# A change to a kernel

A Trainium2 kernel in Tile. Each change is traced through the code before it is run; then its result is given, and at the end why.

## The inputs

From the reference program:

~~~python
D_MODEL = 1024
BATCH = 1
SEQ = 512
DEPTH = 2
N_MIXERS = 2
N_SSD_LAYERS = (DEPTH + 1) // 2
N_HGRN_LAYERS = DEPTH // 2
SSD_EXPAND = 2
SSD_D_INNER = SSD_EXPAND * D_MODEL
SSD_HEAD_DIM = 64
SSD_N_HEADS = SSD_D_INNER // SSD_HEAD_DIM
SSD_N_GROUPS = 4
SSD_HEADS_PER_GROUP = SSD_N_HEADS // SSD_N_GROUPS
SSD_D_STATE = 128
SSD_CONV_WIDTH = 4
SSD_CHUNK = 128
SSD_BC_DIM = SSD_N_GROUPS * SSD_D_STATE
SSD_CONV_DIM = SSD_D_INNER + 2 * SSD_BC_DIM
SSD_IN_DIM = SSD_D_INNER + SSD_CONV_DIM + SSD_N_HEADS
HGRN_EXPAND = 128
HGRN_N_HEADS = D_MODEL // HGRN_EXPAND
HGRN_HEAD_V = D_MODEL // HGRN_N_HEADS
HGRN_CHUNK = 64
HGRN_IN_DIM = 4 * D_MODEL
D_FF = 4 * D_MODEL
PLE_DIM = 256
DEEPNORM_ALPHA = (2.0 * DEPTH) ** 0.25
DEEPNORM_BETA = (8.0 * DEPTH) ** -0.25
LN_EPS = 1e-5
RMS_EPS = 1e-5
kernel_name = "hybrid_ssd_hgrn2_deepnorm_trunk"
~~~

The reference program's inputs, by name, type and shape:

~~~text
x: float32 [1, 512, 1024]
p: float32 [2, 1, 512, 256]
ssd_w_in: float32 [1, 1024, 5152]
ssd_conv_w: float32 [1, 4, 3072]
ssd_conv_b: float32 [1, 3072]
ssd_dt_bias: float32 [1, 32]
ssd_a_log: float32 [1, 32]
ssd_d: float32 [1, 32]
ssd_norm_w: float32 [1, 2048]
ssd_w_out: float32 [1, 2048, 1024]
hgrn_w_in: float32 [1, 1024, 4096]
hgrn_lower_bounds: float32 [1, 1024]
hgrn_norm_w: float32 [1, 128]
hgrn_w_out: float32 [1, 1024, 1024]
ln_g: float32 [2, 2, 1024]
ln_b: float32 [2, 2, 1024]
mlp_w1: float32 [2, 1024, 4096]
mlp_w2: float32 [2, 4096, 1024]
ple_w_proj: float32 [2, 256, 1024]
ple_w_gate: float32 [2, 1024, 1024]
~~~

## The kernel

This version passes the check below. Parts that the changes do not touch are left out, as marked.

~~~python
from contextlib import ExitStack, nullcontext
import numpy as np
import concourse.bass as bass
from concourse import mybir
from concourse._compat import with_exitstack
F32 = mybir.dt.float32
F32R = mybir.dt.float32r
U8 = mybir.dt.uint8
AF = mybir.ActivationFunctionType
ALU = mybir.AluOpType
PSUM = bass.MemoryType.PSUM
P = 128
T = 512
NCH = 4
D = 1024
DI = 2048
NG = 4
FF = 4096
PLE = 256
ALPHA = 4.0 ** 0.25
EPS = 1e-5
LEAD = 100
RAWS = 3
FIRST = 1000
SOON = 40
TURN = 200
PERIODS = ("TTTTTTTT",) + 2 * ("TTQTQTQTQTQTQTQ",) + ("TTTQTQTQTQTQTQQ", "QQQQQQQ")
SUMS = (60, 300, 300, 300)
JOBS = "q0 q1 v0 q2 q3 g0 q4 q5 v1 q6 q7 g1 o".split()
LEADIN = 6.0
GAPS = (6.0, 12.0, 9.0, 9.0), (11.0, 10.0, 10.0, 10.0), (12.0, 11.0, 11.0, 11.0), (10.0, 9.0, 5.0, 4.0), (4.0, 4.0, 5.0, 0.0)
CONSTS = dict(ident=P, triu=P, eps=1, convw=96, convb=24, dskip=16, snw=16, dtc=2, hlb=8, hnw=1)
@with_exitstack
def trunk(ctx: ExitStack, tc, a):
    nc = tc.nc
    pool = lambda name, bufs, **kw: ctx.enter_context(tc.tile_pool(name=name, bufs=bufs, **kw))
    cpool = pool("consts", 1)
    raws = pool("raws", RAWS)
    whip = pool("whip", 6)
# ... lines 40 to 49 left out
    def nm(s):
        uid[0] += 1
        return f"{s}_{uid[0]}"
    def mk(p, shape, tag, dt=F32, **kw):
        return p.tile(list(shape), dt, tag=tag, name=nm(tag), **kw)
    def f32(t):
        return t.bitcast(F32)
    two = dict(cv=2, cm=2)
    mlp = dict(r=8, blk=2, sg=2)
    bufs = dict(ssd=dict(two, xs=4, sz=4, xdt=2, ecs=2, ss=2), mlp0=mlp, hgrn=dict(qx=2, f=2, k=4, qo=2, qt=4, xc=2, gg=2, tot=4, sc=2, scd=2, btok=2), mlp1=mlp)
    phase = []
    def begin(name):
        if phase:
            phase[1].__exit__(None, None, None)
            phase.clear()
        phase.append(tc.tile_pool(name=name, bufs=1, reuse_waits="tile"))
        phase.append(phase[0].__enter__())
        phase.reverse()
        phase.append(bufs[name])
        if name != "ssd":
            nc.gpsimd.memset(tmp("pad", [P, 32]), 0.0)
    def tmp(tag, shape, dt=F32):
        return mk(phase[0], shape, tag, dt, bufs=phase[2].get(tag, 1))
    def bank(p, tag):
        return mk(p, [P, T], tag)
    def bc(ap, axis, n):
        v = ap.unsqueeze(axis)
        shape = list(v.shape)
        shape[axis] = n
        return v.to_broadcast(shape)
    def behind(ins):
        return nullcontext() if ins is None else tc.issue_after(ins.ins)
    def unit(src, lead=LEAD):
        n = src.shape[1]
        with tc.high_priority(offset=lead):
            raw = mk(raws, [P, 1024], "raw")
            nc.sync.dma_start(raw[:, :n], src)
        return split(raw[:, :n], lead)
    def split(f, lead=LEAD):
        n = f.shape[1]
        with tc.high_priority(offset=lead):
            hi = mk(whip, [P, 1024], "whi", F32R)
            nc.scalar.copy(hi[:, :n], f)
            lo = mk(wlop, [P, 1024], "wlo", F32R)
            nc.vector.tensor_sub(lo[:, :n], f, f32(hi[:, :n]))
        return hi, lo
    def mm3(out, sh, sl, mh, ml, start, stop, **kw):
        nc.tensor.matmul(out, sh, mh, start=start, stop=False, **kw)
        nc.tensor.matmul(out, sh, ml, start=False, stop=False, **kw)
        marks["pe"] = nc.tensor.matmul(out, sl, mh, start=False, stop=stop, **kw)
    class Split:
        def __init__(self, n):
            self.hi = [mk(b8, [P, 4, T], "b8", F32R) for _ in range((n + 3) // 4)]
            self.lo = [mk(b8, [P, 4, T], "b8", F32R) for _ in range((n + 3) // 4)]
        def h(self, k, sl=slice(0, T)):
            return self.hi[k // 4][:, k % 4, sl]
        def l(self, k, sl=slice(0, T)):
            return self.lo[k // 4][:, k % 4, sl]
    def project(src, xs, ps, m=P, tok=slice(0, T), hook=None, turn=None):
        hi, lo = src
        for k in range(8):
            c = slice(k * m, (k + 1) * m)
            mm3(ps[:m, tok], hi[:, c], lo[:, c], xs.h(k, tok), xs.l(k, tok), k == 0, k == 7)
            if k == hook:
                turn()
    begin("ssd")
    acc = mk(accp, [P, NCH, D], "acc")
    zero = tmp("y", [P, P])
    with tc.high_priority(offset=FIRST + 100):
        nc.vector.memset(zero, 0.0)
        rest = bank(psm, "pm")
        for i in range(8):
            nc.tensor.matmul(rest[:, 0:P], zero, zero, start=True, stop=True)
    x_s = Split(8)
    early = [(mk(whip, [P, 4, 256], "whi", F32R), mk(wlop, [P, 4, 256], "wlo", F32R)) for _ in range(2)]
    with tc.high_priority(offset=FIRST):
        slots = [acc[:, k, 0:768] for k in range(4)]
        slots += [mk(w4, [P, 2, T], "ab"[k % 2]).rearrange("p a t -> p (a t)")[:, 0:768] for k in range(4)]
        for k in range(8):
            nc.sync.dma_start(slots[k], a["xw"][k])
            if k == 3:
                dtw = mk(raws, [P, 1024], "raw")
                nc.sync.dma_start(dtw[:, :256], a["wdt"])
        for k in range(8):
            hi, lo = (v[:, k % 4, :] for v in early[k // 4])
            x, w = slots[k][:, 0:T], slots[k][:, T:768]
            nc.scalar.copy(x_s.h(k), x)
            if k == 0:
                nc.vector.tensor_copy(hi, w)
            else:
                nc.scalar.copy(hi, w)
            nc.vector.tensor_sub(lo, w, f32(hi))
            nc.vector.tensor_sub(x_s.l(k), x, f32(x_s.h(k)))
    cst = mk(cpool, [P, sum(CONSTS.values())], "cst")
    nc.sync.dma_start(cst, a["cst"])
    cols, at = {}, 0
    for name, n in CONSTS.items():
        cols[name] = cst[:, at : at + n]
        at += n
    ident, triu, eps = cols["ident"], cols["triu"], cols["eps"]
    convw = cols["convw"].rearrange("p (i k) -> p i k", k=4)
    convb, dskip, snw, hlb, hnw = (cols[n] for n in ("convb", "dskip", "snw", "hlb", "hnw"))
    dtc = cols["dtc"]
    ones_l = tmp("cm", [P, P])
    nc.gpsimd.memset(ones_l, 1.0)
    ones_s = mk(cpool, [P, 64], "ones_s")
    nc.gpsimd.memset(ones_s, 1.0 / 512)
    def ln_params(i):
        g = mk(w4, [P, D], "a")
        b = mk(w4, [P, D], "b")
        nc.sync.dma_start(g, a["ln"][2 * i : 2 * i + 1, :].to_broadcast([P, D]))
        nc.sync.dma_start(b, a["ln"][2 * i + 1 : 2 * i + 2, :].to_broadcast([P, D]))
        return g, b
    def layer_norm(c, gb, sums, junk):
        src = acc[:, c, :]
        mv = mk(sm, [P, 2], "lnmv")
        sd = mk(sm, [P, 1], "lnsd")
        nc.vector.tensor_scalar(mv[:, 0:1], sums[:, c, 0:1], sums[:, c, 1:2], -1.0 / D, ALU.add, ALU.mult)
        sq = mk(sm, [P, 2], "lnsq")
        for h in range(2):
            nc.scalar.activation(
                junk(), src[:, h * 512 : (h + 1) * 512], AF.Square, bias=mv[:, 0:1], accum_out=sq[:, h : h + 1]
            )
        nc.vector.tensor_add(mv[:, 1:2], sq[:, 0:1], sq[:, 1:2])
        nc.scalar.activation(sd, mv[:, 1:2], AF.Sqrt, scale=1.0 / D, bias=eps)
        rs = mk(sm, [P, 1], "lnrs")
        nc.vector.reciprocal(rs, sd)
        nc.vector.scalar_tensor_tensor(src, src, mv[:, 0:1], gb[0], ALU.add, ALU.mult)
        return nc.vector.scalar_tensor_tensor(src, src, rs, gb[1], ALU.mult, ALU.add)
    def transpose_split(src, dst, c):
        sl = slice(c * P, (c + 1) * P)
        pts = bank(pst, "pt"), bank(psm, "pm")
        for q, pt in enumerate(pts):
            for j in range(4):
                k = 4 * q + j
                nc.tensor.transpose(pt[:, j * P : (j + 1) * P], src[:, k * P : (k + 1) * P], ident)
        for q, pt in enumerate(pts):
            v = pt.rearrange("p (j t) -> p j t", j=4)
            h = dst.hi[q][:, :, sl]
            with tc.high_priority(offset=TURN):
                nc.scalar.copy(h, v)
                low = nc.vector.tensor_sub(dst.lo[q][:, :, sl], v, f32(h))
        return low
    def out_part(units, n, xs, c, h, first, scale, last=False, sums=None):
        sl = slice(c * P, (c + 1) * P)
        ps = bank(psj, "pj")
        for k in range(n):
            hi, lo = units[k // 2]
            ks = slice((k % 2) * 512, (k % 2 + 1) * 512)
            mm3(ps, xs.h(k, sl), xs.l(k, sl), hi[:, ks], lo[:, ks], k == 0, k == n - 1)
        d = acc[:, c, h * 512 : (h + 1) * 512]
        with tc.high_priority(offset=SOON if last else 0):
            if scale is not None:
                got = None if sums is None else sums[:, c, h : h + 1]
                nc.vector.scalar_tensor_tensor(d, ps, scale[:, c : c + 1], d, ALU.mult, ALU.add, accum_out=got)
            elif sums is not None:
                nc.vector.tensor_tensor_reduce(d, ps, d, 1.0, 0.0, ALU.add, ALU.add, sums[:, c, h : h + 1])
            elif first:
                nc.vector.scalar_tensor_tensor(d, d, ALPHA, ps, ALU.mult, ALU.add)
            else:
                nc.vector.tensor_add(d, ps, d)
    def out_project(w, xs, first, after=None, turned=None, sums=None, scale=None, spread=False):
        if after is not None:
            units = [unit(w[i]) for i in range(4)]
            for c in range(NCH):
                for h in range(2):
                    out_part(units[2 * h : 2 * h + 2], 4, xs, c, h, first, scale, True, sums)
                    if spread and c > 1 and h == 0:
                        with behind(marks["pe"]):
                            turned(c - 2)
                after(c)
                if not spread:
                    turned(c)
        else:
            for h in range(2):
                units = [unit(w[2 * h + i]) for i in range(2)]
                for c in range(NCH):
                    out_part(units, 4, xs, c, h, first, scale)
    def norm(i, junk=lambda: tmp("sg", [P, T])):
        gb = ln_params(i)
        h_s = Split(8)
        sums = mk(sm, [P, NCH, 2], "lnsum")
        def chunk(c):
            with tc.high_priority(offset=SOON if c < 2 or i % 2 == 0 else 0):
                marks["norm", i] = layer_norm(c, gb, sums, junk)
        def turned(c):
            marks["turned", i] = transpose_split(acc[:, c, :], h_s, c)
        return h_s, chunk, turned, sums
    def norm_blocks(i):
# ... lines 239 to 243 left out
        def chunk(c):
            with tc.high_priority(offset=SOON if c < 2 else 0):
                layer_norm(c, gb, sums, lambda: tmp("sg", [P, T]))
        def put(name, cs, f):
            hi, lo = blk[name][:, 0, :, cs], blk[name][:, 1, :, cs]
            nc.scalar.copy(hi, f)
            nc.vector.tensor_sub(lo, f, f32(hi))
        def turned(c):
# ... lines 252 to 254 left out
            for q, pt in enumerate(pts):
                for j in range(4):
                    k = 4 * q + j
                    nc.tensor.transpose(pt[:, j * P : (j + 1) * P], src[:, k * P : (k + 1) * P], ident)
            v = [pt.rearrange("p (j t) -> p j t", j=4) for pt in pts]
            a11, a12 = keep[:, 0, :, cs], keep[:, 1, :, cs]
# ... lines 261 to 279 left out
            def rest():
                put("s1", cs, s1)
                nc.vector.tensor_sub(a12, a12, a11)
                put("s4", cs, a12)
# ... lines 284 to 288 left out
        def put(name, f):
            hi, lo = blk[name][:, 0, ks, :], blk[name][:, 1, ks, :]
            nc.scalar.copy(hi, f)
            nc.vector.tensor_sub(lo, f, f32(hi))
# ... lines 293 to 303 left out
    def weight_sums(w, lead):
        t = [[None, None] for _ in range(4)]
        def load(i, u, src):
            t[i][u] = tmp("r", [P, 1024])
            nc.sync.dma_start(t[i][u], src)
# ... lines 309 to 352 left out
    def ready(dst, n):
        us = []
        for u in range(2):
            with tc.high_priority(offset=LEAD):
                hi = mk(whip, [P, 1024], "whi", F32R)
                nc.sync.dma_start(f32(hi), dst[n, u, 0])
                lo = mk(wlop, [P, 1024], "wlo", F32R)
                nc.sync.dma_start(f32(lo), dst[n, u, 1])
            us.append((hi, lo))
        return us
    def block_product(w, blk, lead, first, after=None, sums=None):
        with behind(marks.pop(("turned", 0), None) if first else None):
            t1, t2, t3, t4 = weight_sums(w, lead)
        seen = set() if first else {(i, j) for i in range(2) for j in range(2)}
        banks = {}
        def product(x, f, name, start, i, j):
# ... lines 369 to 372 left out
            for c in range(2):
                ps = banks[name][c]
                sl = slice(c * P, (c + 1) * P)
                for k in range(4):
                    hi, lo = us[k // 2]
                    ks = slice((k % 2) * 512, (k % 2 + 1) * 512)
                    w_ = hi[:, ks], lo[:, ks]
                    mm3(ps, t[:, 0, k, sl], t[:, 1, k, sl], *w_, start and k == 0, k == 3, skip_group_check=True)
                d = acc[:, 2 - 2 * i + c, j * 512 : (j + 1) * 512]
                with tc.high_priority(offset=SOON if after else 0):
                    if after and f in (w[1][0], t1, t4, w[1][1]):
                        marks["acc"] = nc.vector.tensor_tensor_reduce(
                            d, ps, d, 1.0, 0.0, ALU.add, ALU.add, sums[:, 2 - 2 * i + c, j : j + 1]
                        )
                    elif (i, j) in seen:
                        marks["acc"] = nc.vector.tensor_add(d, ps, d)
                    else:
                        marks["acc"] = nc.vector.scalar_tensor_tensor(d, d, ALPHA, ps, ALU.mult, ALU.add)
            seen.add((i, j))
        p1 = lambda: product("a11", w[0][0], "x", True, 0, 0)
        p2 = lambda: product("a12", w[1][0], "z", True, 0, 0)
        p6 = lambda: product("s2", t2, "x", False, 1, 0)
        p7 = lambda: product("s3", t3, "y", True, 1, 1)
        p5 = lambda: product("s1", t1, "x", False, 1, 1)
        p4 = lambda: product("a22", t4, "y", False, 1, 0)
# ... lines 398 to 405 left out
    def mlp_and_gate(layer, h_s, last, turns=()):
        w1, w2 = a[f"w1_{layer}"], a[f"w2_{layer}"]
        blocks = {}
        def hidden(g):
# ... lines 410 to 414 left out
            for p in range(2):
                tiles = [4 * (2 * g + r) + 2 * p + i for r in range(2) for i in range(2)]
                us = []
                if g == p == 0:
                    for i, m in enumerate(tiles[: 3 if turns else 4]):
                        us.append((unit(w1[m]), bank(psj, "pj")))
                        hook = lambda: None
                        if turns and i != 1:
                            def hook():
                                with behind(marks["pe"]):
                                    turns[i // 2]()
                        project(us[-1][0], h_s, us[-1][1], tok=slice(0, 256), hook=(7, 0, 3, 0)[i], turn=hook)
                zs = []
                for r in range(2):
                    z = mk(w4, [P, 2, T], "ab"[r])
                    for i in range(2):
# ... lines 431 to 433 left out
                        else:
                            ps = bank(psj, "pj")
                            with behind(marks["norm", 0] if (layer, g) == (0, 0) and not (p and r) else None):
                                u = unit(w1[tiles[2 * r + i]])
                            project(u, h_s, ps)
# ... lines 439 to 448 left out
        for g, period in enumerate(PERIODS):
# ... lines 450 to 462 left out
            for n, op in enumerate(period):
                next(tiles if op == "T" else products)
                if 0 < g < 4 and (op == "Q" or n == 1):
                    next(ahead, None)
                if g == 4:
                    for _ in ahead:
                        pass
        x_n = None if last else Split(8)
        late = []
        def turn(h, c):
            sl = slice(c * P, (c + 1) * P)
            pt = bank(psm, "pm") if c % 2 else bank(pst, "pt")
            for j in range(4):
                nc.tensor.transpose(pt[:, j * P : (j + 1) * P], acc[:, c, h * 512 + j * P : h * 512 + (j + 1) * P], ident)
            v = pt.rearrange("p (j t) -> p j t", j=4)
            hh = x_n.hi[h][:, :, sl]
            nc.scalar.copy(hh, v)
            nc.vector.tensor_sub(x_n.lo[h][:, :, sl], v, f32(hh))
        pus, pps, held = {}, {}, {}
        def proj(c, h, parts=1, turn=None):
            if h not in pus:
                pus[h] = unit(a[f"wp_{layer}"][h])
# ... lines 485 to 496 left out
        def product(x, f, c, ps, start, hook=()):
            cs = slice(c * P, (c + 1) * P)
            for k in range(4):
                hi, lo = f[k // 2]
                ks = slice((k % 2) * 512, (k % 2 + 1) * 512)
                mm3(ps, blk[x][:, 0, k, cs], blk[x][:, 1, k, cs], hi[:, ks], lo[:, ks], start and k == 0, k == 3, skip_group_check=True)
                for at in hook:
                    if (c, k) == at[:2]:
                        with behind(marks["pe"]):
                            turned(at[2])
        def finish(c, h, sg):
# ... lines 508 to 512 left out
            for i, part in enumerate(pp):
                cs = slice(i * n, (i + 1) * n)
                d = acc[:, c, h * 512 + i * n : h * 512 + (i + 1) * n]
                nc.vector.tensor_mul(sg[:, cs], part, sg[:, cs])
                (nc.vector if i == len(pp) - 1 else nc.gpsimd).tensor_add(d, sg[:, cs], d)
                if last:
                    nc.sync.dma_start(a["out"][c * P : (c + 1) * P, h * 512 + i * n : h * 512 + (i + 1) * n], d)
# ... lines 520 to 526 left out
        for c in range(2):
            product("a11", f, c, xb[c], True)
            held[c] = tmp("sg", [P, T])
            nc.scalar.copy(held[c], xb[c])
        f = [unit(v) for v in wb[1][0]]
        for c in range(2):
            z = bank(psj, "pj")
            product("a12", f, c, z, True, ((1, 0, 2), (1, 3, 3)))
            sg = held[c]
            with tc.high_priority(offset=TURN):
# ... lines 537 to 544 left out
        for c in range(2):
            product("s3", f, c, y[c], True)
            nc.scalar.copy(sb3[:, c], y[c])
        for rest in later:
# ... lines 549 to 578 left out
            if c:
                proj(1, 1, parts)
            finish(c, 1, sg)
        return x_n, late
    ps = bank(psj, "pj")
    first = [bank(psy, "py0"), bank(psy, "py1")]
    for k in range(8):
        if k == 6:
            for i in range(8):
                for c in range(NCH):
                    nc.tensor.matmul(
                        ps[32 * c : 32 * c + 32, 0:P],
                        dtw[:, 32 * i : 32 * i + 32],
                        slots[i][:, c * P : (c + 1) * P],
                        start=i == 0,
                        stop=i == 7,
                        skip_group_check=True,
                    )
        parts = [tuple(v[:, k % 4, i * P : (i + 1) * P] for v in early[k // 4]) for i in range(2)]
        if k == 0:
            for out, (hi, lo) in zip(first, parts):
                nc.tensor.matmul(out, hi, x_s.h(0), start=True, stop=False)
            for out, (hi, lo) in zip(first, parts):
                nc.tensor.matmul(out, lo, x_s.h(0), start=False, stop=False)
            for out, (hi, lo) in zip(first, parts):
                nc.tensor.matmul(out, hi, x_s.l(0), start=False, stop=False)
        else:
            for out, (hi, lo) in zip(first, parts):
                mm3(out, hi, lo, x_s.h(k), x_s.l(k), False, k == 7)
    row = lambda tag: tmp(tag, [P, P])
    dtb, alog = dtc[:, 0:1], dtc[:, 1:2]
    pre = ps[:, 0:P]
    ab = row("xs")
    nc.scalar.activation(ab, pre, AF.Abs, bias=dtb)
    nc.scalar.activation(ab, ab, AF.Exp, scale=-1.0)
    vb = row("sz")
    nc.vector.tensor_scalar(vb, pre, dtb, 0.0, ALU.add, ALU.max)
    up = row("cv")
    nc.vector.tensor_scalar_add(up, ab, 1.0)
    r1 = row("cbm")
    nc.vector.scalar_tensor_tensor(r1, up, -1.0, ab, ALU.add, ALU.subtract)
    ru = row("btok")
    nc.vector.reciprocal(ru, up)
    nc.vector.tensor_mul(r1, r1, ru)
    nc.scalar.activation(up, up, AF.Ln)
    nc.vector.tensor_sub(up, up, r1)
    dt = row("xdt")
    nc.vector.tensor_add(dt, vb, up)
    ea = mk(cpool, [P, 1], "ea")
    nc.scalar.activation(ea, alog, AF.Exp)
    da = row("xs")
    nc.vector.tensor_scalar(da, dt, ea, -1.0, ALU.mult, ALU.mult)
    cs = row("y")
    nc.vector.tensor_tensor_scan(cs, ones_l, da, 0.0, ALU.mult, ALU.add)
    csd = a["csd"]
    for c in range(NCH):
        nc.sync.dma_start(csd[:, c * P : (c + 1) * P], cs[32 * c : 32 * c + 32, :])
    wt = row("sz")
    nc.scalar.activation(wt, cs, AF.Exp, scale=-1.0, bias=cs[:, P - 1 : P])
    nc.vector.tensor_mul(wt, wt, dt)
    def dt_tail():
        pt = bank(psm, "pm")
        for i, src in enumerate((dt, wt, cs)):
            nc.tensor.transpose(pt[:, i * P : (i + 1) * P], src, ident)
        t = mk(cpool, [P, 3, NCH, 32], "toks")
        nc.vector.tensor_copy(t, pt[:, : 3 * P].rearrange("p (i c h) -> p i c h", i=3, c=NCH))
        return [t[:, i] for i in range(3)]
    def conv_silu(ps, i, out):
        cv = tmp("cv", [P, T])
        nc.scalar.activation(cv, ps, AF.Identity, scale=convw[:, i, 3:4], bias=convb[:, i : i + 1])
        for k in range(3):
            d = 3 - k
            got = nc.vector.scalar_tensor_tensor(
                cv[:, d:], ps[:, : T - d], convw[:, i, k : k + 1], cv[:, d:], ALU.mult, ALU.add
            )
        return got, nc.scalar.activation(out, cv, AF.Silu)
    wssd = a["wssd"]
    def projected(i):
        if i < 2:
            return first[i]
        ps = bank(psj, "pj")
        project(unit(wssd[i - 2]), x_s, ps)
        return ps
    def bc_group(g):
        bcm = []
        for which in range(2):
            ps = projected(10 * g + which)
            t = tmp(("bm", "cm")[which], [P, T])
            conv_silu(ps, 16 + 4 * which + g, t)
            bcm.append(t)
        return bcm
    def bc_prep(bcm, pt, pc):
        bm, cm = bcm
        for c in range(3):
            nc.tensor.transpose(pt[:, c * P : (c + 1) * P], bm[:, c * P : (c + 1) * P], ident)
        btok = tmp("btok", [P, 3, P])
        nc.scalar.copy(btok, pt[:, : 3 * P].rearrange("p (c n) -> p c n", c=3))
        for c in range(NCH):
            sl = slice(c * P, (c + 1) * P)
            nc.tensor.matmul(pc[:, sl], bm[:, sl], cm[:, sl], start=True, stop=True)
        cbm = tmp("cbm", [P, T])
        nc.vector.tensor_mul(
            cbm.rearrange("p (c l) -> p c l", c=NCH), pc.rearrange("p (c l) -> p c l", c=NCH), bc(triu, 1, NCH)
        )
        return btok, cbm, cm
    toks = []
    prep, live, decay, pair, conv = {}, {}, {}, {}, {}
    def x_part(j):
        with behind(conv[1][0] if j == 2 else None):
            ps = projected(10 * (j // 4) + 2 + 2 * (j % 4))
        xs = tmp("xs", [P, T])
        conv[j] = conv_silu(ps, j, xs)
        live[j] = [xs]
    def z_part(j):
        with behind(conv[7][0] if j in (4, 5) else None):
            ps = projected(10 * (j // 4) + 3 + 2 * (j % 4))
        sz = tmp("sz", [P, T])
        nc.scalar.activation(sz, ps, AF.Silu)
        if j in live:
            live[j].insert(1, sz)
        return sz
    def load_decay(j):
        csb = mk(w4, [P, 2, T], "a")
        nc.sync.dma_start(csb, bass.AP(tensor=csd.tensor, offset=csd.offset + 2 * j * T, ap=[[0, P], [T, 2], [1, T]]))
        decay[j] = csb
    def turn_pair(k, pts):
        dt_tok, w_tok, cs_tok = toks
        xw = tmp("xw", [P, 3, 2, 2, 64])
        pair[k] = [xw, mk(sm, [P, 2, 2, NCH], "cd")]
        for t, pt in enumerate(pts):
            xs = live[2 * k + t][0]
            for c in range(NCH):
                nc.tensor.transpose(pt[:, c * P : (c + 1) * P], xs[:, c * P : (c + 1) * P], ident)
        views = [pt.rearrange("p (c h q) -> p c h q", c=NCH, h=2) for pt in pts]
        for t, v in enumerate(views):
            j = 2 * k + t
            nc.vector.tensor_mul(xw[:, :, t], v[:, 0:3], bc(w_tok[:, 0:3, 2 * j : 2 * j + 2], 3, 64))
        for t, v in enumerate(views):
            j = 2 * k + t
            xdt = tmp("xdt", [P, NCH, 2, 64])
            nc.vector.tensor_mul(xdt, v, bc(dt_tok[:, :, 2 * j : 2 * j + 2], 3, 64))
            live[j].append(xdt)
    def decays(j):
        dt_tok, w_tok, cs_tok = toks
        if j % 2 == 0:
            cd = pair[j // 2][1]
            for t in range(2):
                last = decay[j + t].rearrange("p h (c l) -> p h c l", c=NCH)[:, :, :, P - 1]
                nc.scalar.activation(cd[:, t], last, AF.Exp)
        csb = decay.pop(j)
        btok, cbm, cm = prep[j // 4]
        m = mk(w4, [P, 2, T], "b")
        for r in range(2):
            for c in range(NCH):
                sl = slice(c * P, (c + 1) * P)
                nc.vector.tensor_scalar(
                    m[:, r, sl], csb[:, r, sl], cs_tok[:, c, 2 * j + r : 2 * j + r + 1], 0.0, ALU.subtract, ALU.min
                )
        ecs = tmp("ecs", [P, 2, 3 * P])
        nc.scalar.activation(ecs, csb[:, :, P:], AF.Exp)
        nc.scalar.activation(m, m, AF.Exp)
        nc.vector.tensor_mul(m, m, bc(cbm, 1, 2))
        nc.vector.tensor_mul(ecs, ecs, bc(cm[:, P:], 1, 2))
        live[j] += [m, ecs]
    def states(k):
        xw, cd = pair[k]
        btok = prep[k // 2][0]
        ps = bank(pst, "pt"), bank(psm, "pm")
        st = [ps[c // 2][:, c % 2 * 256 : c % 2 * 256 + 256] for c in range(3)]
        for c in range(3):
            nc.tensor.matmul(st[c], btok[:, c, :], xw[:, c].rearrange("p t h q -> p (t h q)"), start=True, stop=True)
        pv = tmp("pv", [P, 3, 2, 2, 64])
        st = [v.rearrange("p (t h q) -> p t h q", t=2, h=2) for v in st]
        with tc.high_priority(offset=LEAD + SOON):
            nc.vector.tensor_copy(pv[:, 0], st[0])
            for c in range(1, 3):
                nc.vector.tensor_mul(pv[:, c], pv[:, c - 1], bc(cd[:, :, :, c], 3, 64))
                nc.vector.tensor_add(pv[:, c], st[c], pv[:, c])
        pair[k].append(pv)
    def mixed(j):
        xs, sz, xdt, m, ecs = live.pop(j)
        pv = pair[j // 2][2][:, :, j % 2]
        yd = bank(psy, "py%d" % (j % 2))
        for c in range(NCH):
            sl = slice(c * P, (c + 1) * P)
            for r in range(2):
                nc.tensor.matmul(yd[64 * r : 64 * r + 64, sl], xdt[:, c, r, :], m[:, r, sl], start=True, stop=c == 0)
            for r in range(2 if c else 0):
                nc.tensor.matmul(
                    yd[64 * r : 64 * r + 64, sl],
                    pv[:, c - 1, r, :],
                    ecs[:, r, (c - 1) * P : c * P],
                    start=False,
                    stop=True,
                )
        return yd, xs, sz
    ys, ss = {}, {}
    def finish(j, yd, xs, sz):
        g, i = j // 4, j % 4
        if i == 0:
            ys[g] = Split(4)
        y = tmp("y", [P, T])
        nc.vector.scalar_tensor_tensor(y, xs, dskip[:, j : j + 1], yd, ALU.mult, ALU.add)
        nc.vector.tensor_mul(y, y, sz)
        w = snw[:, j : j + 1]
        nc.scalar.activation(ys[g].h(i), y, AF.Copy, scale=w)
        nc.vector.scalar_tensor_tensor(ys[g].l(i), y, w, f32(ys[g].h(i)), ALU.mult, ALU.subtract)
        sq = tmp("ss" if i == 0 else "sq", [P, T])
        nc.scalar.activation(sq, y, AF.Square)
        if i == 0:
            ss[g] = sq
        else:
            nc.vector.tensor_add(ss[g], ss[g], sq)
    def rms_group(g, pr):
        for c in range(NCH):
            nc.tensor.matmul(pr[:, 64 * c : 64 * c + 64], ss[g][:, c * P : (c + 1) * P], ones_s, start=True, stop=True)
        ri = mk(sm, [P, NCH], "ri")
        nc.scalar.activation(ri, pr[:, : 64 * NCH].rearrange("p (c n) -> p c n", c=NCH)[:, :, 0], AF.Sqrt, bias=eps)
        nc.vector.reciprocal(ri, ri)
        return ri
    def pieces(g, ri):
        for h in range(2):
            units = [unit(a["wso"][4 * g + 2 * h + i]) for i in range(2)]
            for c in range(NCH):
                out_part(units, 4, ys[g], c, h, False, ri)
                yield
    outs = iter(())
    bcm = {}
    def some(n):
        for _ in range(n):
            next(outs)
    PIECES = {3: (0, 4), 4: (2, 2), 5: (0, 4), 6: (2, 2)}
    with tc.manual_schedule(engines={mybir.EngineType.PE}):
        bcm[0] = bc_group(0)
        for j in range(2):
            load_decay(j)
            x_part(j)
            z_part(j)
        prep[0] = bc_prep(bcm[0], bank(pst, "pt"), bank(psy, "py0"))
        toks.extend(dt_tail())
        turn_pair(0, (bank(psy, "py1"), bank(psj, "pj")))
        for k in range(1, 9):
            i, j = 2 * k, 2 * k + 1
            mine, theirs = PIECES.get(k, (0, 0))
            with behind(conv[1][1] if k == 1 else None):
                decays(i - 2)
            if k < 8:
                if k in (4, 6):
                    bcm[k // 2] = bc_group(k // 2)
                x_part(i)
            else:
                finish(13, *held[:2], z_part(13))
                z_part(14)
            states(k - 1)
            decays(i - 1)
            some(mine)
            if k < 8:
                load_decay(i)
                x_part(j)
                load_decay(j)
            if k in (3, 5, 7):
                outs = pieces(k // 2 - 1, rms_group(k // 2 - 1, bank(psy, "py0")))
            some(theirs)
            if k == 1:
                bcm[1] = bc_group(1)
            elif k < 7:
                z_part(i - 2)
                z_part(i - 1)
            elif k == 7:
                z_part(12)
                some(1)
            else:
                z_part(15)
                some(4)
            if k == 2:
                nc.sync.dma_start(acc, a["x"])
                for c in range(NCH):
                    nc.vector.tensor_scalar(acc[:, c, :], acc[:, c, :], ALPHA, None, ALU.mult)
            done = [mixed(i - 2), (mixed(i - 1))] if k != 7 else [mixed(12)]
            if k == 7:
                live[13].insert(1, None)
                held = mixed(13)
            if k < 8:
# ... lines 862 to 867 left out
    h_s, *after = norm(0, lambda: tmp("cv", [P, T]))
    out_project(a["wso"][12:16], ys[3], False, *after, scale=rms_group(3, bank(psm, "pm")), spread=True)
    begin("mlp0")
    x_s, late = mlp_and_gate(0, h_s, False, [lambda c=c: after[1](c) for c in (2, 3)])
# ... lines 872 to 879 left out
    for t in full:
        nc.gpsimd.memset(t, 0.0)
    lb0 = mk(cpool, [P, 8], "lb0")
    nc.vector.tensor_sub(lb0, hlb, hlb)
    nc.scalar.activation(lb0, lb0, AF.Exp)
    lbr = mk(cpool, [P, 8], "lbr")
    nc.vector.reciprocal(lbr, lb0)
    nc.vector.tensor_mul(lb0, lb0, lbr)
    lb = mk(cpool, [P, 8], "lb")
    nc.vector.tensor_sub(lb, lb0, lb0)
    lbc = mk(cpool, [P, 8], "lbc")
    nc.vector.tensor_scalar(lbc, lb, -1.0, 1.0, ALU.mult, ALU.add)
    def gated(i, which, by_chunk=False):
        name = "vg"[which]
# ... lines 894 to 899 left out
        def part(c, j, un):
            if j == 0:
                ps[c] = bank(psj, "pj")
            sl = slice(c * P, (c + 1) * P)
            for k in range(2):
                hi, lo = (v[:, k * 512 : (k + 1) * 512] for v in un)
                mm3(ps[c], x_s.h(2 * j + k, sl), x_s.l(2 * j + k, sl), hi, lo, j == k == 0, j == 3 and k == 1)
                yield 0.68
            if j == 3:
                for t, half in zip(pair, (0, 256)):
                    nc.scalar.activation(t[:, c, :], ps[c][:, half : half + 256], AF.Silu if which else AF.Copy)
# ... lines 911 to 922 left out
    def qf(h):
# ... lines 924 to 937 left out
        nc.scalar.activation(f, ps[1], AF.Sigmoid)
        nc.scalar.activation(f, f, AF.Identity, scale=lbc[:, h : h + 1], bias=lb[:, h : h + 1])
        kk = tmp("k", [P, T])
        nc.scalar.activation(kk, ps[1], AF.Sigmoid, scale=-1.0)
        nc.scalar.activation(kk, kk, AF.Copy, scale=lbc[:, h : h + 1])
        made["q", h] = q, f, kk
    def out0():
        for h in range(2):
            units = [unit(a["who"][2 * h + i]) for i in range(2)]
            for c in range(NCH):
                sl = slice(c * P, (c + 1) * P)
                ps = bank(psj, "pj")
                for k in range(4):
                    hi, lo = units[k // 2]
                    ks = slice((k % 2) * 512, (k % 2 + 1) * 512)
                    mm3(ps, halves[0].h(k, sl), halves[0].l(k, sl), hi[:, ks], lo[:, ks], k == 0, k == 3)
                    yield 0.68
                d = acc[:, c, h * 512 : (h + 1) * 512]
                nc.vector.scalar_tensor_tensor(d, d, ALPHA, ps, ALU.mult, ALU.add)
    def background():
        values = gated(0, 0, True)
        for _ in range(8):
            yield next(values)
        for f in late:
            f()
        for job in JOBS:
            i = int(job[1:] or 0)
            if job == "v0":
                yield from values
                continue
            yield from out0() if job == "o" else qf(i) if job[0] == "q" else gated(i, "vg".index(job[0]))
# ... lines 969 to 971 left out
    def need(*key):
        while key not in made:
            next(bg)
        return made[key]
    def fill(n):
        credit[0] += n
        while credit[0] > 0:
            n = next(bg, None)
            if n is None:
                return
            credit[0] -= n
    vec = nc.vector
    R = range(2)
    def scores(n):
# ... lines 986 to 996 left out
        def blocks(ps, base, n, moving):
            for r in R:
                for c in range(NCH):
                    for b in range(4):
                        ts = slice(128 * c + 32 * b, 128 * c + 32 * b + 32)
                        nc.tensor.matmul(
                            ps[r][32 * b : 32 * b + 32, base + n * c : base + n * c + n],
                            kk[r][:, ts],
                            moving(r, 4 * c + b),
                            start=True,
                            stop=True,
                        )
        def choose(view, at, psv):
            n = view.shape[3]
            m = masks[:, at : at + 8 * n].rearrange("p (g a b) -> p g a b", g=2, a=n)
            vec.copy_predicated(view, bc(m, 1, NCH), psv)
        pc = own()
        blocks(pc, 0, 80, lambda r, b: q[r][:, 2 * b : 2 * b + 2, :].rearrange("p n x -> p (n x)"))
# ... lines 1015 to 1032 left out
        for r in R:
            two = q4[r][:, :, 16:24].rearrange("p n (j u) -> p n j u", j=2)
            vec.tensor_mul(two, q4[r][:, :, 8:16].rearrange("p n (j u) -> p n j u", j=2), bc(tq[r][:, :, 1:3], 3, 4))
            vec.tensor_mul(q4[r][:, :, 24:28], q4[r][:, :, 20:24], bc(tq[r][:, :, 1], 2, 4))
        for r in R:
            pv = pc[r][:, 0:320].rearrange("p (c g x) -> p c g x", c=NCH, g=2)
            to = small[r].rearrange("p c (g j r) -> p c g r j", g=2, r=4)
            part = lambda t, i, j: t[:, :, :, i:j].rearrange("p c g (r j) -> p c g r j", j=4)
            m = maskf[:, 0:32].rearrange("p (g r j) -> p g r j", g=2, r=4)
            vec.tensor_mul(to, part(pv, 0, 16), bc(m, 1, NCH))
            for back, at, lo, hi in ((1, 0, 16, 28), (2, 24, 28, 36), (3, 40, 36, 40)):
                choose(to[:, :, :, back:, :], at, part(pv, lo, hi))
# ... lines 1045 to 1049 left out
        for r in R:
            out = qt[r].rearrange("p (n j u) -> p n j u", n=32, j=4)
            nc.scalar.copy(out[:, :, 0, :], q4[r][:, :, 0:4])
            vec.tensor_mul(out[:, :, 1, :], q4[r][:, :, 4:8], bc(tq[r][:, :, 0], 2, 4))
            vec.tensor_mul(
                out[:, :, 2:4, :],
                q4[r][:, :, 12:28].rearrange("p n (j x) -> p n j x", j=2)[:, :, :, 4:8],
                bc(bc(tq[r][:, :, 0], 2, 2), 3, 4),
            )
            g = tmp("gg", [P, 32, 2])
# ... lines 1060 to 1062 left out
            kg = kk[r].rearrange("p (n j u) -> p n j u", n=32, j=4)
            vec.tensor_mul(kg[:, :, 0:2, :], kg[:, :, 0:2, :], bc(g, 3, 4))
            vec.tensor_mul(kg[:, :, 2, :], kg[:, :, 2, :], bc(tq[r][:, :, 3], 2, 4))
        for r in R:
            pv = pc[r][:, 0:224].rearrange("p (c g j u) -> p c g j u", c=NCH, g=2, u=4)
# ... lines 1068 to 1076 left out
        for r in R:
            kv, qv = second(kk[r], 16), second(qt[r], 16)
            tv = t16[r].rearrange("p (n two) -> p n two", two=2)
            vec.tensor_mul(kv[:, :, 0, :], kv[:, :, 0, :], bc(tv[:, :, 1], 2, 16))
            vec.tensor_mul(qv[:, :, 1, :], qv[:, :, 1, :], bc(tv[:, :, 0], 2, 16))
            vec.tensor_mul(tots[r][:, 160:176], tv[:, :, 0], tv[:, :, 1])
            vec.tensor_mul(xc[r][:, :, 0:3:2, :], qb[r][:, :, 2:4, :], bc(t32[r][:, :, 1:3], 3, 32))
            vec.tensor_mul(xc[r][:, :, 1, :], xc[r][:, :, 2, :], bc(t32[r][:, :, 1], 2, 32))
        for r in R:
            m = masks[:, 96:112]
            vec.copy_predicated(
                small[r][:, :, 16:32], bc(m, 1, NCH), pc[r][:, 224:288].rearrange("p (c x) -> p c x", c=NCH)
            )
        yield
        pc = [t.rearrange("p (c l) -> p c l", c=NCH) for t in own()]
        tile = lambda r, b: slice(32 * (3 - b if r else b), 32 * (3 - b if r else b) + 32)
        for c in range(NCH):
            for far in range(2):
                for b in range(3 - far):
                    for r in R:
# ... lines 1097 to 1100 left out
                        else:
                            x = qb[r][:, c, b + 1, :]
                            l = slice(32 * b + 32, 32 * b + 64)
                        nc.tensor.matmul(pc[r][tile(r, b), c, l], keys, x, start=True, stop=True)
        tot = []
        for r in R:
# ... lines 1107 to 1110 left out
            vec.tensor_mul(g[:, :, 0], t[:, :, 1], g[:, :, 1])
            vec.tensor_mul(kv[:, :, 0:2, :], kv[:, :, 0:2, :], bc(g, 3, 32))
            vec.tensor_mul(kv[:, :, 2, :], kv[:, :, 2, :], bc(t[:, :, 3], 2, 32))
            tot.append(tots[r][:, 176:180])
            vec.tensor_mul(tot[r], t[:, :, 0], g[:, :, 0])
        for r in R:
            t0 = t32[r][:, :, 0]
            vec.tensor_mul(qb[r][:, :, 1, :], qb[r][:, :, 1, :], bc(t0, 2, 32))
            vec.tensor_mul(qb[r][:, :, 2:4, :], xc[r][:, :, 0:2, :], bc(bc(t0, 2, 2), 3, 32))
        for r in R:
            for b in range(3):
# ... lines 1122 to 1125 left out
    def tail(n):
# ... lines 1127 to 1129 left out
        pt = spare()
        kt = [tmp("btok", [P, 3, P]) for r in R]
        for r in R:
            for c in range(3):
                nc.tensor.transpose(pt[r][:, c * P : (c + 1) * P], kk[r][:, c * P : (c + 1) * P], ident)
            nc.scalar.copy(kt[r], pt[r][:, : 3 * P].rearrange("p (c k) -> p c k", c=3))
        for r in R:
# ... lines 1137 to 1143 left out
        for r in R:
            for c in range(3):
                nc.tensor.matmul(
                    pss[r][:, c * P : (c + 1) * P], kt[r][:, c, :], v[:, c, r * P : (r + 1) * P], start=True, stop=True
                )
            nc.scalar.copy(sv[r][:, 0], pss[r][:, 0:P])
            for c in range(1, 3):
                vec.scalar_tensor_tensor(
                    sv[r][:, c], sv[r][:, c - 1], tot[r][:, c : c + 1], pss[r][:, c * P : (c + 1) * P], ALU.mult, ALU.add
                )
        yield
        po = spare()
        o = [tmp("qo", [P, 32, 28]).rearrange("p a b -> p (a b)")[:, :T].rearrange("p (c v) -> p c v", c=NCH) for r in R]
        for r in R:
            vs = slice(r * P, (r + 1) * P)
            for c in range(NCH):
                sl = slice(c * P, (c + 1) * P)
                nc.tensor.matmul(po[r][:, sl], full[r][:, c, :], v[:, c, vs], start=True, stop=c == 0)
                if c:
                    nc.tensor.matmul(po[r][:, sl], qt[r][:, sl], sv[r][:, c - 1, :], start=False, stop=True)
        ms = mk(sm, [P, 2, NCH], "hms")
        for r in R:
            for c in range(NCH):
                nc.scalar.activation(
                    o[r][:, c, :], po[r][:, c * P : (c + 1) * P], AF.Square, accum_out=ms[:, r, c : c + 1]
                )
        nc.scalar.activation(ms, ms, AF.Sqrt, scale=1.0 / P, bias=eps)
        ri = mk(sm, [P, 2, NCH], "hri")
        vec.reciprocal(ri, ms)
        for r in R:
            vs = slice(r * P, (r + 1) * P)
            for c in range(NCH):
                vec.scalar_tensor_tensor(
                    o[r][:, c, :], po[r][:, c * P : (c + 1) * P], ri[:, r, c : c + 1], sg[:, c, vs], ALU.mult, ALU.mult
                )
        yield
        pt = spare()
        for r in R:
            i = (2 * n + r) % 4
            for c in range(NCH):
                nc.tensor.transpose(pt[r][:, c * P : (c + 1) * P], o[r][:, c, :], ident)
            nc.scalar.activation(s.h(i), pt[r], AF.Copy, scale=hnw[:, 0:1])
            vec.scalar_tensor_tensor(s.l(i), pt[r], hnw[:, 0:1], f32(s.h(i)), ALU.mult, ALU.subtract)
        yield
    halves = []
    with tc.manual_schedule(engines={mybir.EngineType.PE}):
        need("q", 1)
        old = iter(())
        for n, gaps in enumerate(GAPS):
# ... lines 1193 to 1200 left out
            for i, amount in enumerate(gaps):
                next(old, None)
                next(new, None)
                fill(amount)
            old = tail(n) if n < 4 else None
        for _ in bg:
            pass
    h_s, *after = norm(2, lambda: tmp("qo", [P, 32, 28]).rearrange("p a b -> p (a b)")[:, :T])
    out_project(a["who"][4:8], halves[1], False, *after)
    begin("mlp1")
    mlp_and_gate(1, h_s, True)
    phase[1].__exit__(None, None, None)
def _masks():
    s = np.arange(P)[:, None] % 32
    n, j, r = np.unravel_index(np.arange(32), (2, 4, 4))
    by_r = np.lexsort((j, r, n)).reshape(2, 16)
# ... lines 1217 to 1227 left out
def _tiles_m(w):
    k, m = w.shape
    return np.ascontiguousarray(w.reshape(k // P, P, m // P, P).transpose(2, 1, 0, 3)).reshape(m // P, P, k)
def _tiles_g(w):
    k = w.shape[0]
    v = w.reshape(k // 512, 2, 2, P, 2, 512).transpose(0, 4, 1, 3, 2, 5)
    return np.ascontiguousarray(v).reshape(k // 128, P, D)
def _tiles_h(w):
    k = w.shape[0]
    v = w.reshape(k // 256, 2, P, 2, 512).transpose(3, 0, 2, 1, 4)
    return np.ascontiguousarray(v).reshape(k // 128, P, D)
def _cols(v):
    return np.ascontiguousarray(v.reshape(-1, P).T)
def _rows(v):
    return np.ascontiguousarray(v.reshape(-1, P, v.shape[1]).transpose(1, 0, 2))
def kernel(**inputs):
# ... lines 1244 to 1262 left out
    dtc = np.tile(np.stack([g["ssd_dt_bias"][0], g["ssd_a_log"][0]], axis=1), (4, 1))
    consts = {
        "ident": np.eye(P, dtype=f),
        "triu": np.triu(np.ones((P, P), f)),
        "eps": np.full((P, 1), EPS, f),
        "convw": np.ascontiguousarray(cw.T.reshape(24, P, 4).transpose(1, 0, 2)).reshape(P, 96),
        "convb": _cols(g["ssd_conv_b"][0]),
# ... lines 1270 to 1297 left out
    for name, v in arrays.items():
        v = np.ascontiguousarray(v)
        feeds[f"in_{name}"] = v
        args[name] = nc.dram_tensor(f"in_{name}", v.shape, mybir.dt.from_np(v.dtype), kind="ExternalInput").ap()
    for i in range(2):
        args[f"pre_{i}"] = nc.dram_tensor(f"pre_{i}", (4, 2, 2, P, D), F32).ap()
    args["csd"] = nc.dram_tensor("csd", (32, T), F32).ap()
    args["out"] = nc.dram_tensor("out_0", (T, D), F32, kind="ExternalOutput").ap()
# ... lines 1306 to 1310 left out
~~~

## The check

Each version is built for the chip and then run in the instruction-level simulator with its race detector on. The run must end, and the outputs must be finite and agree with the reference within bounds. A version can fail by a data race, a semaphore race, a deadlock, NaN or inf, wrong values, a read of memory that it has not written, or a refusal by the build. The simulator fills memory that was never written with NaN and refuses most reads of bytes that still belong to an earlier tile. Tile gives a tile its slot at its first write; tiles of one tag take their slots in the order in which the code first writes them, while other ready work may be reordered; a deadlock over slots is found when the kernel is built.

## Change 1, to the kernel above

~~~diff
--- before.py
+++ after.py
@@ -641,7 +641,9 @@
         for i, src in enumerate((dt, wt, cs)):
             nc.tensor.transpose(pt[:, i * P : (i + 1) * P], src, ident)
         t = mk(cpool, [P, 3, NCH, 32], "toks")
-        nc.vector.tensor_copy(t, pt[:, : 3 * P].rearrange("p (i c h) -> p i c h", i=3, c=NCH))
+        v = pt[:, : 3 * P].rearrange("p (i c h) -> p i c h", i=3, c=NCH)
+        nc.vector.tensor_copy(t[:, 0:2], v[:, 0:2])
+        nc.vector.tensor_scalar(t[:, 2], v[:, 2], -1.0, None, ALU.mult)
         return [t[:, i] for i in range(3)]
     def conv_silu(ps, i, out):
         cv = tmp("cv", [P, T])
@@ -702,7 +704,7 @@
         nc.sync.dma_start(csb, bass.AP(tensor=csd.tensor, offset=csd.offset + 2 * j * T, ap=[[0, P], [T, 2], [1, T]]))
         decay[j] = csb
     def turn_pair(k, pts):
-        dt_tok, w_tok, cs_tok = toks
+        dt_tok, w_tok = toks[:2]
         xw = tmp("xw", [P, 3, 2, 2, 64])
         pair[k] = [xw, mk(sm, [P, 2, 2, NCH], "cd")]
         for t, pt in enumerate(pts):
@@ -719,7 +721,7 @@
             nc.vector.tensor_mul(xdt, v, bc(dt_tok[:, :, 2 * j : 2 * j + 2], 3, 64))
             live[j].append(xdt)
     def decays(j):
-        dt_tok, w_tok, cs_tok = toks
+        neg_tok = toks[2]
         if j % 2 == 0:
             cd = pair[j // 2][1]
             for t in range(2):
@@ -731,13 +733,10 @@
         for r in range(2):
             for c in range(NCH):
                 sl = slice(c * P, (c + 1) * P)
-                nc.vector.tensor_scalar(
-                    m[:, r, sl], csb[:, r, sl], cs_tok[:, c, 2 * j + r : 2 * j + r + 1], 0.0, ALU.subtract, ALU.min
-                )
+                nc.scalar.activation(m[:, r, sl], csb[:, r, sl], AF.Exp, bias=neg_tok[:, c, 2 * j + r : 2 * j + r + 1])
         ecs = tmp("ecs", [P, 2, 3 * P])
         nc.scalar.activation(ecs, csb[:, :, P:], AF.Exp)
-        nc.scalar.activation(m, m, AF.Exp)
-        nc.vector.tensor_mul(m, m, bc(cbm, 1, 2))
+        nc.vector.scalar_tensor_tensor(m, m, 1.0, bc(cbm, 1, 2), ALU.min, ALU.mult)
         nc.vector.tensor_mul(ecs, ecs, bc(cm[:, P:], 1, 2))
         live[j] += [m, ecs]
     def states(k):
~~~

### Trace

1. The hunks in order.
 - `dt_tail`: the one copy of three planes into `toks` becomes a copy of planes 0 and 1 plus a VectorE `tensor_scalar` that writes plane 2 times -1.0.
 - `turn_pair`: unpacks `toks[:2]`.
 - `decays`, head: takes `neg_tok = toks[2]`.
 - `decays`, loop: eight VectorE subtract-and-min instructions into `m` (tag "b" of `w4`) become eight ScalarE `Exp` activations with a `[P,1]` bias.
 - `decays`, tail: the in-place `Exp` of `m` goes, and `tensor_mul` by `cbm` becomes `scalar_tensor_tensor` with min 1.0, then multiply.

2. Shapes of `toks`. `t` is [128, 3, 4, 32], and `v` is the PSUM view of 384 columns in the same order. `t[:, 0:2]` takes columns 0..255, and `t[:, 2]` takes 256..383 as [128, 4, 32]. Together they write all 384 elements, so no element of `toks` is left unwritten. Both instructions read one PSUM tensor and write fp32 to SBUF, which the Trainium skill's PSUM page allows for VectorE. `None` as second scalar with only op0 is the form that `nc.vector.tensor_scalar(acc[:, c, :], acc[:, c, :], ALPHA, None, ALU.mult)` also has.

3. Does any reader still expect positive `cs` in plane 2? `turn_pair` uses only `dt_tok` and `w_tok`. `decays` is the only printed user of plane 2. The chunk decay reads `decay[j + t]`, and `ecs` reads `csb`; both come from `csd`, whose sign is unchanged. The sign flip is therefore consistent: `Exp(csb + neg_tok)` is exp(cs[l] - cs[s]). The few lines left out near the end of the manual schedule are not guessed at.

4. Bias operand. For j = 0, r = 0, c = 0 it is `neg_tok[:, 0, 0:1]`; for j = 7, r = 1, c = 2 it is `neg_tok[:, 2, 15:16]`; for j = 15, r = 1, c = 3 it is `neg_tok[:, 3, 31:32]`. Each is [128, 1] fp32 in SBUF, in range. The ScalarE page gives out = func(scale * in + bias) with a per-partition pointer bias, so the operand is legal.

5. Ordering. `m` is now first written by ScalarE, then read and written by VectorE, then read by PE in `mixed`. All are tile accesses that Tile tracks, so the RAW edges get semaphores. `csb` is read by the eight activations, the `ecs` activation and the `cd` activation, all before its slot's release. `toks.extend(dt_tail())` stands before the first `decays`.
 Could the "b" slot deadlock? First writes of that tag keep their code order: `m` is first written where it was before, inside the same `decays(j)`. The new writer waits on `csb` and `toks`, neither of which waits on `m`. No cycle appears.

6. Space and banks. No new tile is made; `v` is only a view. Nothing changes in size, and the transposes still fill one bank, "pm".

7. The `scalar_tensor_tensor` shapes: `m` is [128, 2, 512]; `bc(cbm, 1, 2)` is [128, 1, 512] broadcast to [128, 2, 512]. All inputs are SBUF tiles starting at partition 0, so no two inputs start in different quadrants. Result: min(m, 1.0) * cbm, the same value as exp(min(d, 0)) * cbm for every finite m, since exp is monotone and exp(0) = 1.

8. What does the activation write before the clamp? Previously `0.0, ALU.subtract, ALU.min` bounded the argument at 0, so the exp never passed 1. Now the argument is cs[l] - cs[s] over the whole 128 x 128 square, including l < s.
 `da` is -dt * exp(alog), hence negative, and `tensor_tensor_scan` adds it over 128 tokens, so cs falls along the chunk. For l >= s the difference is at most 0. For l < s it is positive, the largest being l = 0, s = 127: the sum of 127 values of dt * exp(alog).

9. How large is that sum? fp32 exp overflows above about 88.7, so an average dt * exp(alog) above 0.70 reaches inf. dt is softplus of a projection plus bias, made by the `Abs`, `Exp`, `Ln` lines. With dt around 0.1 and exp(alog) around 8 the sum is about 101; with dt around 0.8 and exp(alog) = 1 it is also about 101. With dt at 0.01 and exp(alog) at 4 it is only 5. The values of `ssd_dt_bias` and `ssd_a_log` are not printed, so the size rests on the spread over 32 heads and 4 chunks; a single head in a single chunk suffices.

10. Does an inf survive to the outputs? On the masked side, min(inf, 1.0) is 1.0, and `cbm` there is a product with the zero of `triu`, so the result is 0. No inf * 0 is formed, because the min stands before the multiply. `mixed` would receive correct values. The reading of step 7 thus extends to inf as arithmetic, and neither F nor a NaN output follows.

11. The inf is nevertheless stored in `m` by the activation and read by the VectorE instruction. The ScalarE page says the special result covers +Inf of the input; a finite input beyond the range saturates high, and nothing printed bounds it below inf. A run with finiteness watched on intermediate writes meets the inf at the first `decays` whose head decays hard. That is "on the way", ahead of any output.

12. Remaining places. The first `decays(0)` stands under `behind(conv[1][1])`, a ScalarE activation, and `issue_after` adds edges only on that engine: the new activations queue behind the Silu of `x_part(1)`, which is earlier in code and does not depend on `m`. This closes.

13. Weighing. Signs, shapes, operands and ordering hold. The riskiest access is the unclamped `Exp` into `m`: it is repaired arithmetically by `ALU.min`, but only after an inf may have been stored. Decay strengths usual for such heads put at least one over 88 in a 128-token chunk. The likely forecast is an inf on the way; a pass remains possible if the inputs decay gently or only outputs are watched.

Verdict before the run: it produces NaN or inf (chance of passing: 38 in 100).

### Result

The version produced NaN or inf.

~~~text
NonfiniteError: dt.float32@a_37_294_set+128:[[1024, 128], [1, 128]]_acted has 1 nonfinite elements, 0.006103515625%
~~~

## Trying a fix

Step 11 found it. `a_37` carries tag "a", so the acted operand is `csb`; +128 with row 1024 and 128 columns is r = 0, c = 1 of the new `Exp`. One of 16384 elements (0.0061%) overflowed. The argument must be bounded before `Exp`; `Relu` does so on ScalarE.

~~~diff
--- before.py
+++ after.py
@@ -643,6 +643,5 @@
         t = mk(cpool, [P, 3, NCH, 32], "toks")
         v = pt[:, : 3 * P].rearrange("p (i c h) -> p i c h", i=3, c=NCH)
-        nc.vector.tensor_copy(t[:, 0:2], v[:, 0:2])
-        nc.vector.tensor_scalar(t[:, 2], v[:, 2], -1.0, None, ALU.mult)
+        nc.vector.tensor_copy(t, v)
         return [t[:, i] for i in range(3)]
     def conv_silu(ps, i, out):
@@ -722,5 +721,5 @@
             live[j].append(xdt)
     def decays(j):
-        neg_tok = toks[2]
+        cs_tok = toks[2]
         if j % 2 == 0:
             cd = pair[j // 2][1]
@@ -734,7 +733,10 @@
             for c in range(NCH):
                 sl = slice(c * P, (c + 1) * P)
-                nc.scalar.activation(m[:, r, sl], csb[:, r, sl], AF.Exp, bias=neg_tok[:, c, 2 * j + r : 2 * j + r + 1])
+                nc.scalar.activation(
+                    m[:, r, sl], csb[:, r, sl], AF.Relu, scale=-1.0, bias=cs_tok[:, c, 2 * j + r : 2 * j + r + 1]
+                )
         ecs = tmp("ecs", [P, 2, 3 * P])
         nc.scalar.activation(ecs, csb[:, :, P:], AF.Exp)
+        nc.scalar.activation(m, m, AF.Exp, scale=-1.0)
         nc.vector.scalar_tensor_tensor(m, m, 1.0, bc(cbm, 1, 2), ALU.min, ALU.mult)
         nc.vector.tensor_mul(ecs, ecs, bc(cm[:, P:], 1, 2))
~~~

`Relu` stores max(cs[s] - cs[l], 0), and `Exp` with scale -1.0 turns it into exp(min(cs[l] - cs[s], 0)), at most 1 for any decay strength. The sign of plane 2 returns to positive with its only printed reader. No tile or slot is added, and the eight per-chunk instructions stay on ScalarE. The remaining risks are a left-out reader of plane 2, which the original sign would suit, and `Relu` itself, which no printed line uses. A pass is likely. Chance of passing: 91 in 100.

The patched version passed the check.

The pass confirms that bounding the argument before `Exp` ends the overflow, with `Relu` accepted; the patched version was not run on a chip. The patch cures the fault. It gives up the negated plane and the single-pass exponential: one whole-tile `Exp` of `m` returns, while subtract and clamp stay off VectorE. `ALU.min` against 1.0 stays but is no longer needed. No hunk was tested alone.

## Why change 1 failed

The deciding rule is the arithmetic of the code: an exponential stays finite only if its argument is bounded before it, and a clamp on its result comes after the infinity is stored. Before the change, `0.0, ALU.subtract, ALU.min` kept every exponent at or below 0, on the masked side l < s too.

On a chip (not run) the code's arithmetic turns the value into min(inf, 1.0) = 1, then multiplies by the zero of `triu`, so only the checker objects.

The trace in hindsight. Step 8 decided it: the clamp had moved behind the exponential, leaving l < s unbounded. Step 11 carried this to a stored infinity ahead of any output. The sums recount: 127 × 0.8 is 101.6, 127 × 0.04 is 5.08, and 0.70 × 127 is 88.9.

Steps 9 and 13 rested on a guess about decay strengths, since the values of `ssd_dt_bias` and `ssd_a_log` are not printed. The result settles that doubt: one element of one 128 by 128 block overflowed. It also settles that an intermediate infinity stops the run. Step 10's claim that the outputs would stay correct was not tested: the failing run stopped earlier, and the patched version forms no such infinity.

To carry over. When a clamp is moved from the argument of an exponential to its result, evaluate the largest argument on the masked entries too: a later min and mask can make the product right while the stored intermediate is already infinite.
